# A change to a kernel

A Trainium2 kernel in raw Bass. Each change is traced through the code before it is run; then its result is given, and at the end why.

## The inputs

From the reference program:

~~~python
D_MODEL = 2048
BATCH = 1
SEQ = 256
DEPTH = 1
CONV_CH = 1024
CONV_K = 31
N_HEADS = 8
QK_NOPE = 128
QK_ROPE = 64
V_HEAD = 128
QK_HEAD = QK_NOPE + QK_ROPE
Q_LORA = 768
KV_LORA = 512
ATTN_CH = N_HEADS * V_HEAD
MIX_WIDTH = CONV_CH + ATTN_CH
IN_COLS = 2 * CONV_CH + Q_LORA + KV_LORA + QK_ROPE
ROPE_THETA = 10000.0
Q_BLOCK = 128
D_FF = ((8 * D_MODEL // 3 + 255) // 256) * 256
EPS = 1e-6
HEAD_DIM = 128
N_GDN_HEADS = 8
N_MOBA_HEADS = 8
GDN_WIDTH = N_GDN_HEADS * HEAD_DIM
MOBA_WIDTH = N_MOBA_HEADS * HEAD_DIM
MIX_WIDTH_2 = GDN_WIDTH + MOBA_WIDTH
IN_PROJ_WIDTH = 4 * GDN_WIDTH + 2 * N_GDN_HEADS + 3 * MOBA_WIDTH
GDN_CONV = 4
GDN_CHUNK = 64
MOBA_BLOCK = 256
MOBA_TOPK = 3
MOBA_Q_CHUNK = 64
REL_BUCKETS = 32
REL_MAX_DIST = 128
MEM_LEN = 256
N_XATTN_HEADS = 4
XATTN_WIDTH = N_XATTN_HEADS * HEAD_DIM
D_FF_2 = 5632
FFN_CONV = 3
NEG = -1e30
_drawn_inputs = setup_inputs
def setup_inputs(seed=0):
    out = dict(first_inputs(seed))
    for name, value in second_inputs(seed + 1).items():
        if name != "x":
            out[name + "_2"] = value
    return out
def setup_inputs(seed=0):
    import zlib
    import numpy as np
    out = dict(_drawn_inputs(seed))
    spreads = {}
    factors = {'conv_ln_b': 3.629,
     'mix_norm_g_2': 4.787,
     'gdn_norm_g_2': 8.0,
     'moba_norm_g_2': 23.018,
     'xattn_norm_g_2': 8.0,
     'mem_norm_g_2': 8.0,
     'ffn_norm_g_2': 6.32,
     'ffn_conv_b_2': 22.25,
     'final_norm_g_2': 8.026}
    for name, (base, spread) in spreads.items():
        noise = np.random.default_rng([zlib.crc32(name.encode()), seed]).standard_normal(out[name].shape)
        drawn = base * np.exp(spread * noise) if base else spread * noise
        out[name] = __import__('jax').numpy.asarray(drawn.astype(out[name].dtype))
    for name, factor in factors.items():
        out[name] = (out[name] * factor).astype(out[name].dtype)
    return out
~~~

## The kernel

This version passes the check below. Parts that the changes do not touch are left out, as marked.

~~~python
import math
from contextlib import ExitStack
import numpy as np
import concourse.bass as bass
from concourse import mybir
F32 = mybir.dt.float32
F32R = mybir.dt.float32r
I32 = mybir.dt.int32
ACT = mybir.ActivationFunctionType
ALU = mybir.AluOpType
AX = mybir.AxisListType
P = 128
T = 256
# ... lines 14 to 16 left out
EPS = 1e-6
H = 8
# ... lines 19 to 22 left out
CC = 8
# ... lines 24 to 33 left out
KB = 1024
# ... lines 35 to 77 left out
    def __init__(self, name, turns, groups, x, scale=None, form="wide", column=None):
        self.name, self.turns, self.groups, self.x, self.scale = name, turns, groups, x, scale
# ... lines 80 to 83 left out
        self.sem, self.names, self.n = sem, names, 0
    def reach(self, ins, name):
        assert self.names[self.n] == name, (self.names[self.n], name)
        self.n += 1
        ins.then_inc(self.sem, 1)
    def wait(self, eng, name):
        eng.wait_ge(self.sem, self.names.index(name) + 1)
class Chain:
    def __init__(self, sem):
        self.sem, self.n = sem, 0
    def step(self, ins):
        self.n += 1
        ins.then_inc(self.sem, 1)
    def sync(self, eng):
        eng.wait_ge(self.sem, self.n)
    def link(self, eng, ins):
        self.step(ins)
        self.sync(eng)
def build(nc, A, out):
    with ExitStack() as ctx:
        def sem(name):
            return ctx.enter_context(nc.semaphore(name))
        base = (nc.sbuf_base + 31) // 32 * 32
        def sb(name, shape, dt=F32, at=None):
            return nc.alloc_sbuf_tensor_at(name, shape, dt, offset=at)
        top = [base]
        def room(nbytes):
            a = top[0]
            top[0] += (nbytes + 31) // 32 * 32
            assert top[0] <= nc.sbuf_usable_end, (top[0], nc.sbuf_usable_end)
            return a
# ... lines 115 to 122 left out
        a_ar = room(88 * KB)
        h2 = sb("h2", [P, FC, 2, T], F32R, a_ar)
        ar = sb("ar", [P, 88, T], F32, a_ar)
        cols = sb("cols", [P, NCOL], F32, room(4 * NCOL))
        ident = sb("ident_s", [P, P], F32, room(4 * P))
        ones = sb("ones", [P, P], F32, room(4 * P))
        a_half = room(4 * KB)
        half = sb("half", [P, 4, T], F32, a_half)
# ... lines 131 to 133 left out
        rs_x = sb("rs_x", [P, T], F32, room(KB))
        a_ssq = room(4 * KB)
        ssq = sb("ssq", [P, 4, T], F32, a_ssq)
        st_y = sb("st_y", [P, T], F32, room(KB))
        st_v = sb("st_v", [P, T], F32, room(KB))
        small = sb("small", [P, 2, 64], F32, room(512))
        rs_col = sb("rs_col", [P, 3, TT], F32, room(32))
        def col(name, k=0, n=1, rows=P):
            b, size = COLUMNS[name]
            return cols[0:rows, b + k:b + k + n]
        ps = ctx.enter_context(nc.psum_tensor("ps", [P, 8, W], F32))
# ... lines 145 to 153 left out
        ZA, ZZ, BA, ZB, VN2 = 0, 0, 32, 33, 49
        RQK, RBETA, RG = 85, 86, 87
# ... lines 156 to 169 left out
        masks = sb("masks_s", [P, 8, P], F32, a_ssq)
# ... lines 171 to 173 left out
        def w_cols(w, at, width):
            v = w.rearrange("(c p) n -> p c n", p=P)
            return lambda i, k0, kn: [(slice(0, kn), slice(0, width), v[:, k0:k0 + kn, at:at + width])]
        def w_loop(w, at, step=W):
            v = w.rearrange("(c p) n -> p c n", p=P)
            return lambda i, k0, kn: [(slice(0, kn), slice(0, W), v[:, k0:k0 + kn, bass.ds(i * step + at, W)])]
        def w_heads(w, per, h0, n, off, width):
# ... lines 181 to 186 stand in the diff
        def attn_first(src, p0):
            return lambda i, k0, kn: src(i, (p0 + k0 + 8) % DC, kn)
# ... lines 189 to 201 left out
        GEMMS = [
# ... lines 203 to 219 left out
            Gemm("ffn", 11, [group(w_loop(A["w_gate"], 0), 4, kind="gate"),
                             group(w_loop(A["w_up"], 0), 4, kind="up")], x2c, rs_x),
# ... lines 222 to 228 stand in the diff
                             [group(w_cols(A["w_in_2"], 4112 + (4 + k) * W, W), 4, out=(ar, VN2 + 2 * k, H // 2), kind="v") for k in range(2)] +
                             [group(w_cols(A["w_in_2"], 3072 + k * W, W), 4, out=(ar, ZZ + 4 * k, 0)) for k in range(2)],
                 x2c, rs_x, form="narrow", column=1),
# ... lines 232 to 262 left out
                g.per_unit += [len(gr["at"])] * (2 * gr["tiles"])
# ... lines 264 to 353 left out
        def pair(gr, b):
            M = len(gr["at"])
# ... lines 356 to 367 left out
        def evict_act(act, g, i, gr):
            e = g.e0 + gr["e"] + i * g.ops
            M = len(gr["at"])
# ... lines 371 to 568 left out
        def chunk(where, first, step, i, n=None):
# ... lines 570 to 574 left out
        def bc(v, n):
            return (v if isinstance(v, bass.AP) else v[:]).unsqueeze(1).to_broadcast([P, n, T]) if n > 1 else (v if isinstance(v, bass.AP) else v[:]).unsqueeze(1)
# ... lines 577 to 580 left out
        def ahead(eng, split, evict, g, between=None, filler=None):
# ... lines 582 to 615 left out
        def multiply(pe, g, *stats, between=None, filler=None, at=FIRST + 1):
            def body(i, first=0, last=g.units):
                for u in range(first, last):
# ... lines 619 to 647 left out
                    for m, c0 in enumerate(gr["at"]):
# ... lines 649 to 651 left out
                        if gr["form"] == "wide":
                            bank = ps[:, gr["banks"] + m, :]
# ... lines 654 to 676 left out
            if stats:
                between = (at, sums)
# ... lines 679 to 701 left out
                with pe.Fori(1, g.turns) as i:
                    body(i)
# ... lines 704 to 710 stand in the diff
                            ("ffn2", 4), ("final", 4)]:
            STATS[name] = (len(STATS), sum(p - (n in TAIL) for n, (_, _, p) in STATS.items()), parts)
# ... lines 713 to 718 left out
        squares = sem("squares")
        summed, folded = sem("summed"), sem("folded")
        st_sum = sem("st_sum")
        st_var = sem("st_var")
# ... lines 723 to 725 left out
        st_done = sem("st_done")
# ... lines 727 to 731 left out
        sq_buf = [gate, up]
# ... lines 733 to 754 left out
        def prep_act(act, name, src, gain, ready=None, square=None, after=None, c0=0, count=None):
            off, n, first = PREPS[name]
            x2 = PREP_TO.get(name, x2_)
            if after:
                act.wait_ge(products, AHEAD_P + G[after].p0 + G[after].turns * G[after].products)
            for c in range(c0, c0 + (count or n)):
                if ready:
                    act.wait_ge(*ready(c))
                if gain is None:
                    ins = nc.scalar.activation(x2[:, first + c, 0, :], src(c), ACT.Copy)
                else:
                    ins = nc.scalar.activation(x2[:, first + c, 0, :], src(c), ACT.Copy,
                                               scale=gain(c))
                ins.then_inc(x_hi, 1)
                if square and (c % 4 == 3 or c == n - 1):
                    square_act(act, square, c // 4, src, c - c // 4 * 4 + 1)
        def prep_dve(dve, name, src, gain, square=None, c0=0, count=None):
            off, n, first = PREPS[name]
            x2 = PREP_TO.get(name, x2_)
            for c in range(c0, c0 + (count or n)):
                dve.wait_ge(x_hi, off + c + 1)
                hi = x2[:, first + c, 0, :].bitcast(F32)
                if gain is None:
                    ins = nc.vector.tensor_tensor(x2[:, first + c, 1, :], src(c), hi, ALU.subtract)
                else:
                    ins = nc.vector.scalar_tensor_tensor(x2[:, first + c, 1, :], src(c), gain(c), hi,
                                                         ALU.mult, ALU.subtract)
                ins.then_inc(x_lo, 1)
                if square and (c % 4 == 3 or c == n - 1):
                    reduce_dve(dve, square, c // 4, c - c // 4 * 4 + 1)
        def prep_steps_act(act, name, src, gain, ready, after=None, first=None):
# ... lines 786 to 794 left out
        def square_act(act, name, k, src, n, ready=None):
            _, before, _ = STATS[name]
            if before + k - 1 > 0:
                act.wait_ge(summed, before + max(0, k - 1))
            if k == 0 and earlier(name) and earlier(name)[-1][0] in TAIL:
                act.wait_ge(st_sum, STATS[name][0])
            if ready:
                act.wait_ge(*ready(4 * k + n - 1))
            nc.scalar.activation(sq_buf[k % 2][:, 0:n, :], span(src, 4 * k, n), ACT.Square).then_inc(squares, 1)
# ... lines 804 to 813 left out
        def span(src, c, n):
            return src.whole[:, src.first + c:src.first + c + n, :]
        def reduce_dve(dve, name, k, n, src=None):
            r, before, _ = STATS[name]
            if src is None:
                dve.wait_ge(squares, squares_before(name) + k + 1)
                view = sq_buf[k % 2][:, 0:n, :]
            else:
                view = span(src, 4 * k, n)
            if k == 0 and r:
                dve.wait_ge(st_sum, r - (name == "kv"))
            at = SUM_AT.get(name, 0) + k
            if src is None and n == 4:
                fold_dve(dve, ssq[:, at:at + 1, :], view, folds_before(name) + k + 1)
                return
            nc.vector.tensor_reduce(ssq[:, at, :], view.rearrange("p c t -> p t c"), AX.X, ALU.add)\
                .then_inc(summed, 1)
        def earlier(name):
            return [(n, p) for n, (r, _, p) in STATS.items() if r < STATS[name][0]]
# ... lines 833 to 842 stand in the diff
            if r:
                pe.wait_ge(st_done, r)
            for name in names:
                _, before, parts = STATS[name]
                pe.wait_ge(summed, before + parts)
                for k in range(parts):
                    ins = nc.tensor.matmul(sum_out(name), ones[:], ssq[:, SUM_AT.get(name, 0) + k, :],
                                           start=(k == 0), stop=(k == parts - 1))
            ins.then_inc(st_sum, len(names))
        def sum_rows(pe, name):
            r, before, parts = STATS[name]
            pe.wait_ge(st_done, r)
            pe.wait_ge(summed, before + parts - 1)
            for k in range(parts - 1):
                nc.tensor.matmul(sum_out(name), ones[:], ssq[:, k, :], start=(k == 0), stop=False)
        def sum_quarter(pe, name, k):
            r, _, parts = STATS[name]
            if k == 0:
                pe.wait_ge(st_done, r)
            pe.wait_ge(sq_half, list(STREAM_STAT.values()).index(name) + 1)
            for c in range(4):
                if c == 2:
                    pe.wait_ge(squares, squares_before(name) + k + 1)
                ins = nc.tensor.matmul(sum_out(name), ones[:], sq_buf[k % 2][:, c, :],
                                       start=(k == 0 and c == 0), stop=(k == parts - 1 and c == 3))
            ins.then_inc(st_sum if k == parts - 1 else summed, 1)
        def sum_mixed(pe, name):
            r, before, parts = STATS[name]
            pe.wait_ge(st_done, r)
            pe.wait_ge(squares, squares_before(name) + parts)
            for c in range(4):
                nc.tensor.matmul(sum_out(name), ones[:], sq_buf[(parts - 1) % 2][:, c, :], start=(c == 0), stop=False)
            pe.wait_ge(summed, before + parts - 1)
            for k in range(parts - 1):
                ins = nc.tensor.matmul(sum_out(name), ones[:], ssq[:, k, :], start=False, stop=(k == parts - 2))
            ins.then_inc(st_sum, 1)
        LN_EXP = "natural_log_exp_and_others"
# ... lines 880 to 885 stand in the diff
                act.wait_ge(st_sum, r + 1)
# ... lines 887 to 904 stand in the diff
                v, y = var_of(name)
                newton(dve, v, y, norm(name)[1]).then_inc(st_done, 1)
                dve.wait_ge(st_done, r + 1)
        def newton(dve, v, y, dst):
            dve_chain.link(dve, nc.vector.scalar_tensor_tensor(v, v, -0.5, y, ALU.mult, ALU.mult))
            dve_chain.link(dve, nc.vector.tensor_tensor(v, v, y, ALU.mult))
            return nc.vector.scalar_tensor_tensor(dst, v, 1.5, y, ALU.add, ALU.mult)
        act_chain = Chain(sem("act_chain"))
        dve_chain = Chain(sem("dve_chain"))
# ... lines 914 to 917 left out
        def gain_of(name):
            return lambda c: col(name, c)
# ... lines 920 to 929 left out
        C1, C2 = 6.28125, 0.0019350051879882812
# ... lines 931 to 936 stand in the diff
            rope.wait(dve, "ang")
# ... lines 938 to 951 left out
            dve_chain.link(dve, nc.vector.tensor_scalar(tmp_c, tmp_c, PI, -PI, ALU.min, ALU.max))
# ... lines 953 to 959 stand in the diff
            pe.wait_ge(evicted, G["w_out"].e0)
# ... lines 961 to 1008 left out
        diag_done, conv_pe = sem("diag_done"), sem("conv_pe")
        def diag(k, s):
            return diag_x2[k][:, s, :] if s < DG else diag_ar[k][:, s - DG, :]
        def diag_steps(act):
            act.wait_ge(products, AHEAD_P + G["uq"].p0)
            act.wait_ge(aux_loaded, 16 * N_AUX)
            for k, c in enumerate((CC - 1, CV)):
                for s in range(CONV_K):
                    nc.scalar.activation(diag(k, s), ident[:], ACT.Copy,
                                         scale=col("conv_w", c * CONV_K + CONV_K - 1 - s)).then_inc(diag_done, 1)
# ... lines 1019 to 1050 left out
        o_summed, o_kept = sem("o_summed"), sem("o_kept")
# ... lines 1052 to 1146 left out
        def attn_bias(dve, a, h):
# ... lines 1148 to 1153 left out
            bank = ps[:, 4 + n % 2, 0:w0 + w1]
            if a.bias:
                ins = nc.vector.scalar_tensor_tensor(s, bank, a.scale, a.bias(h), ALU.mult, ALU.add)
# ... lines 1157 to 1187 left out
        hn_sq, hn_rows, hn_root = sem("hn_sq"), sem("hn_rows"), sem("hn_root")
        hn_var = sem("hn_var")
        hn_done, hn_spread, hn_used = sem("hn_done"), sem("hn_spread"), sem("hn_used")
# ... lines 1191 to 1193 left out
        def headnorm_squares(act, src, sq, r):
            nc.scalar.activation(sq(r), span(src, 8 * r, 8), ACT.Square).then_inc(hn_sq, 1)
        def headnorm_root(act, name):
# ... lines 1197 to 1210 stand in the diff
                if h % 8 == 7:
                    yield
            p0 = SPREADS[name]
            pe.wait_ge(hn_done, k + 1)
            for hp in range(n // 2):
                if hp >= 4:
                    pe.wait_ge(hn_used, p0 + hp - 3)
                for hh in range(2):
                    last = spread(4 + hp % 4, hh, rows, 2 * hp + hh)
                last.then_inc(hn_spread, 1)
# ... lines 1221 to 1236 stand in the diff
                dve.wait_ge(hn_spread, p0 + hp + 1)
                v2 = span(src, 2 * hp, 2).rearrange("p c t -> p (c t)")
                if extra and hp < 4:
                    ins = nc.vector.scalar_tensor_tensor(v2, v2, extra, ps[:, 4 + hp % 4, :], ALU.mult, ALU.mult)
                else:
                    ins = nc.vector.tensor_tensor(v2, v2, ps[:, 4 + hp % 4, :], ALU.mult)
# ... lines 1243 to 1246 left out
        def rel_pool(pool):
            pool.wait_ge(products, AHEAD_P + G["qkv_a"].p0)
            column_pool(pool, 1, rs_x, "mix2")
            pool.dma_start(masks[:], A["masks"]).then_inc(mask_in, 16)
            pool.dma_start(rel_hot[:], A["hot"]).then_inc(rel_in, 16)
            pool.dma_start(rel_neg[:], A["hot_neg"]).then_inc(rel_in, 16)
            pool.dma_start(rel_b[:], A["rel_bias_2"]).then_inc(rel_in, 16)
# ... lines 1254 to 1281 left out
        def idle(n):
            for _ in range(n):
                yield
        def gconv_taps(dve, b):
# ... lines 1286 to 1289 left out
            for s in range(GDN_K):
                if s:
                    dve.wait_ge(gc_tap, b * 15 + 4 * s)
                for m in range(4):
# ... lines 1294 to 1298 left out
                    else:
                        if s == GDN_K - 1 and m == 3:
                            dve.wait_ge(gc_tap, b * 15 + 15)
                        ins = nc.vector.scalar_tensor_tensor(y[:, s:T], u[:, 0:T - s], w, y[:, s:T],
# ... lines 1303 to 1348 left out
            return t[:, base:base + 4, :].rearrange("p c t -> p (c t)").rearrange("p (n k) -> p n k", k=P)
        bb_ = [half_prob(BB0), half_prob(0, half)]
# ... lines 1351 to 1360 stand in the diff
        eg_nat = small[:, 1, 0:16]
        def part(v, s):
# ... lines 1363 to 1369 left out
        gt = Milestones(sem("gdn_pe"), ["g_nat", "G_row", "nat", "kk0", "G_rows0", "G_rows1", "b_rows0", "kk1", "b_rows1",
# ... lines 1371 to 1373 left out
        gs = Milestones(sem("gdn_act"), ["beta", "ea", "e", "l", "x0", "x1", "qdec0", "dt0", "qdec1", "dt1", "vb0", "k0", "T00", "T01"] +
                        [f"{x}{l}{s}" for l in levels for x in ("W", "T") if (l, x) != (LV - 1, "T") for s in range(2)] +
                        ["u", "wT", "S1", "o"])
        gv = Milestones(sem("gdn_dve"), ["ya", "ny", "ab", "m", "sp", "g", "g_nat", "G_row", "nat", "gd", "dt0", "nk", "dt1",
                                         "at0a", "at0", "at1a", "at1", "qk0", "qk1", "vb1", "U00", "U01", "k1", "qd"] +
# ... lines 1379 to 1384 stand in the diff
            pool.wait_ge(mask_in, 16)
            for s in range(2):
# ... lines 1387 to 1394 left out
            for l in levels:
                if l < LV - 1:
                    for s in range(2):
                        gt.wait(pool, f"W{l}{s}")
                        level(l + 1, s)
        def mixer_dve(dve):
            tt, ts = nc.vector.tensor_tensor, nc.vector.tensor_scalar
# ... lines 1402 to 1413 left out
            yield
            next(l2)
# ... lines 1416 to 1423 stand in the diff
            gv.reach(tt(sp_t, sp_v, sp_y, ALU.max), "ab")
            gv.reach(ts(sp_v, sp_v, 0.0, None, ALU.max), "m")
# ... lines 1426 to 1428 left out
            yield
            gs.wait(dve, "l")
# ... lines 1431 to 1445 stand in the diff
            dve_chain.link(dve, nc.vector.tensor_copy(b_nat, ps[:, 7, 32:64].rearrange("p (c k) -> p c k", c=2)))
            gv.reach(nc.vector.tensor_copy(gl_nat, ps[:, 7, 64:80]), "nat")
            gv.wait(dve, "nat")
            gv.reach(tt(gl_nat, gl_nat, G_nat[:, 0, :], ALU.subtract), "gd")
            yield
            def decays(s):
                gt.wait(dve, f"G_rows{s}")
# ... lines 1453 to 1462 left out
            gs.wait(dve, "x1")
# ... lines 1464 to 1524 left out
        def gated(dve, s):
# ... lines 1526 to 1528 left out
            nc.vector.tensor_tensor(o, o, ar[:, ZZ + 4 * s:ZZ + 4 * s + 4, :], ALU.mult).then_inc(applied, 1)
            apply.n += 1
            dve.wait_ge(applied, apply.n)
# ... lines 1532 to 1535 left out
        def mixer_act(act):
            nc_a = nc.scalar.activation
            a = ATTN["moba"]
            copy = lambda out, src: nc_a(out, src, ACT.Copy)
            gconv_silu(act, 4)
# ... lines 1541 to 1552 stand in the diff
            act.preload_act_table_set("natural_log")
            gs.reach(nc_a(sp_t, sp_t, ACT.Ln, bias=1.0), "l")
# ... lines 1555 to 1559 left out
            def decayed(s):
                gt.wait(act, f"G_rows{s}")
# ... lines 1562 to 1643 left out
        def mixer_pe(pe, hn):
            mm, tr = nc.tensor.matmul, nc.tensor.transpose
# ... lines 1646 to 1657 left out
                next(l2)
                yield
# ... lines 1660 to 1680 stand in the diff
                gt.reach(last, f"{name}{s}")
            def rows_over(row, first, s, name):
                for h in range(4 * s, 4 * s + 4):
                    last = spread(6 + h // 2 - 2 * s, h % 2, row, first + h)
                gt.reach(last, f"{name}{s}")
# ... lines 1686 to 1705 stand in the diff
            gv.wait(pe, "at1")
            grams(6, 1, q_of, "qk")
# ... lines 1708 to 1716 left out
            gs.wait(pe, "vb0")
# ... lines 1718 to 1799 left out
                attn_weigh(pe, a, h)
                yield
# ... lines 1802 to 1853 stand in the diff
            refine(dve, "ln")
# ... lines 1855 to 1861 left out
            yield
# ... lines 1863 to 1875 stand in the diff
                    next(taps, None)
# ... lines 1877 to 1879 left out
        def apply(dve, src, n, first=0):
            v = span(src, first, n)
            nc.vector.tensor_tensor(v, v, bc(st_y, n), ALU.mult).then_inc(applied, 1)
            apply.n += 1
            dve.wait_ge(applied, apply.n)
        apply.n = 0
        ADDS = 6
# ... lines 1887 to 1893 stand in the diff
            sp.dma_start(cols[:, 0:DC], A["cols"][:, 0:DC]).then_inc(cols_first, 16)
# ... lines 1895 to 1897 left out
        def _(pool):
# ... lines 1899 to 1905 stand in the diff
            pool.dma_start(pos_i[:], A["positions"].partition_broadcast(P).rearrange("a b t -> a (b t)")).then_inc(aux_loaded, 16)
            pool.dma_start(causal[:], A["causal"]).then_inc(aux_loaded, 16)
            pool.dma_start(rope_m[:], A["rope_m"]).then_inc(aux_loaded, 16)
# ... lines 1909 to 1911 left out
            gt.wait(pool, f"W{LV - 1}1")
            gp.wait(pool, f"B{LV - 1}1")
            rel_back_pool(pool)
            gt.wait(pool, "o")
            pool.wait_ge(biased, 2 * H)
            pool.dma_start(ar[:, MEM:MEM + DC, :], A["mem"]).then_inc(mem_in, 16)
            column_pool(pool, 2, rs_x, "mem")
        def norm(name):
            return {"x": (D, rs_x[:]), "q": (768, rs_x[:]), "kv": (512, rs_kv), "mean": (1024, None),
                    "ln": (1024, st_y[:]), "conv": (1024, st_y[:]), "attn": (1024, st_y[:]), "mix": (D, st_y[:]),
                    "ffn": (D, rs_x[:]), "ff": (D, st_y[:]), "mix2": (D, rs_x[:]), "mem": (D, rs_x[:]),
                    "xq": (D, rs_x[:]), "ffn2": (D, rs_x[:]), "final": (D, st_y[:])}[name]
        def root(act, name):
            root_act(act, name, norm(name)[0])
        def refine(dve, name):
            refine_dve(dve, name)
# ... lines 1928 to 1935 left out
        u_src, attn_src, q_src, kv_src = source(ar, Z1), source(ar, O1), source(ar, Z1 + 16), source(ar, Z1 + 22)
# ... lines 1937 to 1939 left out
        def _(act):
# ... lines 1941 to 1965 left out
            ahead_("ukv")
# ... lines 1967 to 1978 stand in the diff
            ahead_("ffn")
# ... lines 1980 to 2023 left out
        def _(dve):
# ... lines 2025 to 2030 left out
            def add_norm(name, src, prep, pgain, g):
# ... lines 2032 to 2038 left out
                def low(c0, n):
# ... lines 2040 to 2072 left out
            run_("ukv", filler)
            ahead_("w_out")
# ... lines 2075 to 2086 stand in the diff
            ahead_("ffn")
            add_norm("mix", mix_out, "ffn", "pre_ffn", G["ffn"])
# ... lines 2089 to 2127 left out
                nc.vector.scalar_tensor_tensor(tx[:, c, :], xt[:, c, :], col("final", c), st_y[:],
                                               ALU.mult, ALU.mult).then_inc(out_ready, 1)
        @block.tensor
        def _(pe):
# ... lines 2132 to 2138 left out
            conv = long_conv_pe(pe)
# ... lines 2140 to 2142 left out
            for _ in range(5):
                next(conv)
# ... lines 2145 to 2152 stand in the diff
            multiply(pe, G["qkv_a"], "mix2", at=DC // 2)
            hn = headnorm_pe(pe, "moba", H, moba_sq, rows_hn)
# ... lines 2155 to 2158 left out
            pe.wait_ge(st_done, STATS["xq"][0] + 1)
            attention_pe(pe, ATTN["cross"], [lambda e: e.wait_ge(*groups_out("xq")()), lambda e: e.wait_ge(*all_evicted("xkv")())])
            multiply(pe, G["xo"])
            pe.wait_ge(o_kept, 2 * H + XH)
# ... lines 2163 to 2168 left out
    return np.ascontiguousarray(v.reshape(-1, P).T)
def layout(inputs):
# ... lines 2171 to 2177 stand in the diff
           "conv_ln_g": "conv_ln_g", "conv_ln_b": "conv_ln_b", "conv_out": "conv_out_norm",
           "attn_out": "attn_out_norm", "post_mix": "post_mix_norm", "pre_ffn": "pre_ffn_norm",
# ... lines 2180 to 2182 left out
    parts = {k: _chunks(a[v]) for k, v in vec.items()}
# ... lines 2184 to 2189 left out
    for k, (_, n) in COLUMNS.items():
# ... lines 2191 to 2208 left out
~~~

## The check

Each version is built for the chip and then run in the instruction-level simulator with its race detector on. The run must end, and the outputs must be finite and agree with the reference within bounds. A version can fail by a data race, a semaphore race, a deadlock, NaN or inf, wrong values, a read of memory that it has not written, or a refusal by the build. The simulator fills memory that was never written with NaN and refuses most reads of bytes that still belong to an earlier tile. The race detector takes semaphore waits and drains, with what follows from them, as order. Queue order serves between TensorE's matmuls and transposes, except in the row-tile case below; on another engine it does not order a compute instruction's write after an earlier compute instruction's read, whatever the distance. It also counts as data races, when nothing orders them, two engines on one PSUM bank and 32-partition quadrant, reads included; two matmuls from different row tiles of one tiling mode into one bank and quadrant; and two Pool instructions in which different Q7 cores both read or both write the same 16 partitions, the cores being counted from each operand's start partition. A wait on an engine's compute instruction covers its earlier compute instructions. Most reads of SBUF or PSUM bytes last written under another tensor's name are refused, padding included.

## Change 1, to the kernel above

~~~diff
--- before.py
+++ after.py
@@ -181,6 +181,10 @@
             v = w.rearrange("(c p) (h d) -> p c h d", p=P, d=per)
             return lambda i, k0, kn: [
                 (k, slice(0, n * width), v[:, k0 + k, h0:h0 + n, off:off + width]) for k in range(kn)]
+        def w_twice(w, at, shift):
+            v = w.rearrange("(c p) n -> p c n", p=P)
+            return lambda i, k0, kn: [(slice(0, kn), slice(b, b + n), v[:, k0:k0 + kn, at:at + n])
+                                      for b, n in ((0, shift), (shift, P - shift))]
         FULL = [0, 128, 256, 384]
         def group(src, tiles, kc=KC, at=FULL, out=None, kind="z", parts=1, p0=0, banks=None):
             return dict(src=src, tiles=tiles, kc=kc, at=at, out=out, kind=kind, parts=parts, p0=p0, banks=banks)
@@ -222,7 +226,7 @@
             Gemm("down", 2, [group(w_loop(A["w_down"], 0, 1024), 11, out=(tx, 16, 8), kind="sum"),
                              group(w_loop(A["w_down"], 512, 1024), 11, out=(tx, 20, 8), kind="sum")], h2c),
             Gemm("qkv_a", 1, [group(w_cols(A["w_in_2"], W * c, W), 4, out=(ar, ZA + 4 * c, 0)) for c in range(2)] +
-                             [group(w_cols(A["w_in_2"], 4096, 128), 4, at=[0], out=(ar, BA, 0))] +
+                             [group(w_twice(A["w_in_2"], 4096, 32), 4, at=[0], out=(ar, BA, 0), parts=2)] +
                              [group(w_cols(A["w_in_2"], W * c, W), 4, out=(ar, ZA + 4 * c, 0)) for c in range(2, 6)],
                  x2c, rs_x),
             Gemm("mix2b", 1, [group(w_cols(A["w_in_2"], 4112 + k * W, W), 4, out=(ar, ZB + 4 * k, 0)) for k in (0, 2, 1, 3)] +
@@ -704,7 +708,7 @@
             if filler:
                 finish(filler)
         MIXED = {"ffn", "mix2"}
-        TAIL = MIXED | {"mix", "ff", "final"}
+        TAIL = MIXED | {"attn", "mix", "ff", "final"}
         STATS = {}
         for name, parts in [("x", 4), ("q", 2), ("kv", 1), ("attn", 2), ("mean", 2), ("ln", 2), ("conv", 2),
                             ("mix", 4), ("ffn", 4), ("ff", 4), ("mix2", 4), ("mem", 4), ("xq", 4),
@@ -833,10 +837,10 @@
         def squares_before(name):
             return sum(p for n, p in earlier(name) if n != "mean")
         SUM_AT = {"kv": 2, "mean": 2}
-        SUM_BANK = {name: 3 if name in ("q", "kv", "mix", "ff", "mix2", "final") else 7 for name in STATS}
+        SUM_BANK = {name: 1 if name == "attn" else 6 if name == "mean" else 3 if name in ("q", "kv", "mix", "ff", "mix2", "final") else 7 for name in STATS}
         POST_GAIN = {"mix": "post_mix", "ff": "post_ffn"}
         def sum_out(name):
-            c = T if name in ("kv", "mean") else 0
+            c = T if name == "kv" else 0
             return ps[:, SUM_BANK[name], c:c + T]
         def sum_pe(pe, *names):
             r = STATS[names[0]][0]
@@ -880,6 +884,17 @@
         VAR_AT = {"kv": (rs_kv, ar[:, 56, :])}
         def var_of(name):
             return VAR_AT.get(name, (st_v[:], st_y[:]))
+        attn_sq = sem("attn_sq")
+        def sum_attn(pe):
+            r, before, _ = STATS["attn"]
+            pe.wait_ge(st_done, r)
+            pe.wait_ge(summed, before + 1)
+            nc.tensor.matmul(sum_out("attn"), ones[:], ssq[:, 0, :], start=True, stop=False)
+            pe.wait_ge(attn_sq, 1)
+            for c in range(3):
+                nc.tensor.matmul(sum_out("attn"), ones[:], sq_buf[1][:, c, :], start=False, stop=False)
+            pe.wait_ge(squares, squares_before("attn") + 2)
+            nc.tensor.matmul(sum_out("attn"), ones[:], sq_buf[1][:, 3, :], start=False, stop=True).then_inc(st_sum, 1)
         def root_act(act, name, n):
             r = STATS[name][0]
             if name == "mean":
@@ -887,18 +902,23 @@
                 nc.scalar.activation(rs_x[:], sum_out(name), ACT.Copy, scale=1.0 / n).then_inc(st_root, 1)
                 return
             v, y = var_of(name)
-            act.preload_act_table_set(LN_EXP)
+            if name != "attn":
+                act.preload_act_table_set(LN_EXP)
             act.wait_ge(st_var, roots_before(name) + 1)
             act_chain.link(act, nc.scalar.activation(y, v, ACT.Ln))
             nc.scalar.activation(y, y, ACT.Exp, scale=-0.5).then_inc(st_root, 1)
         def roots_before(name):
             r = STATS[name][0]
             return r - (r > STATS["mean"][0])
-        def refine_dve(dve, *names):
+        def variance_dve(dve, name):
+            dve.wait_ge(st_sum, STATS[name][0] + 1)
+            nc.vector.tensor_scalar(var_of(name)[0], sum_out(name), 1.0 / norm(name)[0], EPS, ALU.mult, ALU.add)\
+                .then_inc(st_var, 1)
+        def refine_dve(dve, *names, between=None):
             for name in names:
-                n, _ = norm(name)
-                dve.wait_ge(st_sum, STATS[name][0] + 1)
-                nc.vector.tensor_scalar(var_of(name)[0], sum_out(name), 1.0 / n, EPS, ALU.mult, ALU.add).then_inc(st_var, 1)
+                variance_dve(dve, name)
+            if between:
+                between()
             for name in names:
                 r = STATS[name][0]
                 dve.wait_ge(st_root, r + 1)
@@ -931,6 +951,7 @@
         C3 = 2 * math.pi - C1 - C2
         def rope_tables_dve(dve):
             dve.wait_ge(aux_loaded, 16 * N_AUX)
+            dve_chain.step(nc.vector.tensor_tensor(sel[:], ident[0:48, 0:16], ident[0:48, 32:48], ALU.add))
             rope.reach(nc.vector.tensor_copy(tmp_r, pos_i[:]), "f")
             rope.wait(dve, "f")
             rope.reach(nc.vector.tensor_scalar(ang, tmp_r, col("inv_freq"), None, ALU.mult), "ang")
@@ -953,7 +974,7 @@
             rope.reach(nc.vector.tensor_scalar(tmp_r, tmp_r, PI, -PI, ALU.min, ALU.max), "s2")
         def rope_tables_act(act):
             rope.wait(act, "s2")
-            act.wait_ge(dve_chain.sem, 1)
+            act.wait_ge(dve_chain.sem, 2)
             rope_s.reach(nc.scalar.activation(ar[:, SIN, :], tmp_r, ACT.Sin), "sin")
             rope_s.reach(nc.scalar.activation(ar[:, COS, :], tmp_c, ACT.Sin), "cos")
         def rope_pe(pe):
@@ -1197,14 +1218,14 @@
             k = HN_AT[name]
             act.preload_act_table_set(LN_EXP)
             act.wait_ge(hn_var, k + 1)
-            act_chain.link(act, nc.scalar.activation(st_y[0:16, :], st_v[0:16, :], ACT.Ln))
-            nc.scalar.activation(st_y[0:16, :], st_y[0:16, :], ACT.Exp, scale=-0.5).then_inc(hn_root, 1)
+            act_chain.link(act, nc.scalar.activation(st_y[0:48, :], st_v[0:48, :], ACT.Ln))
+            nc.scalar.activation(st_y[0:48, :], st_y[0:48, :], ACT.Exp, scale=-0.5).then_inc(hn_root, 1)
         def headnorm_pe(pe, name, n, sq, rows):
             k, s0 = HN_AT[name], HN_SQ[name]
             for h in range(n):
                 if h % 8 == 0:
                     pe.wait_ge(hn_sq, s0 + h // 8 + 1)
-                last = nc.tensor.matmul(ps[0:16, 7, 0:T], zsel[:, 15 - h:31 - h], sq(h // 8)[:, h % 8, :],
+                last = nc.tensor.matmul(ps[0:48, 7, 0:T], zsel[:, 15 - h:63 - h], sq(h // 8)[:, h % 8, :],
                                         start=(h == 0), stop=(h == n - 1))
                 if h == n - 1:
                     last.then_inc(hn_rows, 1)
@@ -1221,16 +1242,21 @@
                 if hp % 2:
                     yield
         def spread(bank, hh, rows, h):
-            return nc.tensor.matmul(ps[:, bank, hh * T:(hh + 1) * T], ident[0:16, h:h + 1].to_broadcast([16, P]),
+            return nc.tensor.matmul(ps[:, bank, hh * T:(hh + 1) * T], sel[:, h:h + 1].to_broadcast([48, P]),
                                     rows, start=True, stop=True)
+        def two_parts(dve, rows, v, v_lo):
+            dve_chain.link(dve, nc.vector.tensor_copy(rows, v))
+            low = rows[32:48, :]
+            return nc.vector.tensor_tensor(low, v_lo, low.bitcast(F32), ALU.subtract)
         def headnorm_dve(dve, name, src, n, scale, rows, extra=None):
             k = HN_AT[name]
             dve.wait_ge(hn_rows, k + 1)
-            v, y = st_v[0:16, :], st_y[0:16, :]
-            nc.vector.tensor_scalar(v, ps[0:16, 7, 0:T], scale, EPS, ALU.mult, ALU.add).then_inc(hn_var, 1)
+            v, y = st_v[0:48, :], st_y[0:48, :]
+            nc.vector.tensor_scalar(v, ps[0:48, 7, 0:T], scale, EPS, ALU.mult, ALU.add).then_inc(hn_var, 1)
             yield
             dve.wait_ge(hn_root, k + 1)
-            newton(dve, v, y, rows).then_inc(hn_done, 1)
+            dve_chain.link(dve, newton(dve, v, y, y))
+            two_parts(dve, rows, y, st_y[32:48, :]).then_inc(hn_done, 1)
             yield
             p0 = SPREADS[name]
             for hp in range(n // 2):
@@ -1351,10 +1377,11 @@
         wt_, s1_ = bb_
         qdec_ = half_prob(TM)
         qd_ = ar[:, ZA:ZA + 8, P:T]
-        sp_v, sp_y, sp_t = (half[0:16, k, :] for k in range(3))
-        row_b, row_g = ar[0:16, RBETA, :], ar[0:16, RG, :]
-        rows_hn = ar[0:16, RQK, :]
-        g_nat = small[:, :, 16:32]
+        sp_v, sp_y, sp_t = (half[0:48, k, :] for k in range(3))
+        row_b, row_g = half[0:48, 3, :], half[0:48, 1, :]
+        rows_r = sb("rows_r", [48, 3, T], F32R, a_ar + RQK * KB)
+        rows_hn, rows_b, rows_g = (rows_r[:, k, :] for k in range(3))
+        g_nat = st_v[:, 0:96].rearrange("p (c k) -> p c k", c=2)
         G_nat = small[:, :, 32:48]
         b_nat = small[:, :, 48:64]
         gl_nat = small[:, 0, 0:16]
@@ -1379,6 +1406,7 @@
                         [f"U{l}{s}" for l in levels for s in range(2)] + ["vnew"])
         gp = Milestones(sem("gdn_pool"), ["B00", "B01", "qk0", "qk1"] + [f"B{l}{s}" for l in levels for s in range(2)])
         z_act = sem("z_act")
+        parts_done = sem("parts_done")
         def gdn_pool(pool):
             def level(l, s):
                 gp.reach(nc.gpsimd.tensor_tensor(bb_[s], part(at_, s), mask(l, NP // 2), ALU.mult), f"B{l}{s}")
@@ -1416,8 +1444,8 @@
             next(taps)
             finish(taps)
             yield
-            ba = ar[0:16, BA, :]
-            gv.reach(ts(sp_v, ba, col("dt_bias", rows=16), None, ALU.add), "ya")
+            ba = ar[0:48, BA, :]
+            gv.reach(ts(sp_v, ba, col("dt_bias", rows=48), None, ALU.add), "ya")
             gv.wait(dve, "ya")
             gv.reach(ts(sp_y, sp_v, -1.0, None, ALU.mult), "ny")
             gv.wait(dve, "ny")
@@ -1431,15 +1459,19 @@
             gv.wait(dve, "m")
             gv.reach(tt(sp_v, sp_v, sp_t, ALU.add), "sp")
             gv.wait(dve, "sp")
-            gv.reach(ts(sp_v, sp_v, small[0:16, 0, 0:1], -1.0, ALU.mult, ALU.mult), "g")
+            gv.reach(ts(sp_v, sp_v, small[0:48, 0, 0:1], -1.0, ALU.mult, ALU.mult), "g")
             next(l2)
             finish(l2)
             yield
+            gs.wait(dve, "beta")
+            two_parts(dve, rows_b, row_b, half[32:48, 3, :]).then_inc(parts_done, 1)
             gt.wait(dve, "g_nat")
-            gv.reach(nc.vector.tensor_copy(g_nat, ps[:, 7, 0:32].rearrange("p (c k) -> p c k", c=2)), "g_nat")
+            gv.reach(nc.vector.tensor_copy(g_nat, ps[:, 7, 0:96].rearrange("p (c k) -> p c k", c=2)), "g_nat")
             yield
             gt.wait(dve, "G_row")
-            gv.reach(nc.vector.tensor_copy(row_g, ps[0:16, 6, 0:T]), "G_row")
+            gv.reach(nc.vector.tensor_copy(row_g, ps[0:48, 6, 0:T]), "G_row")
+            gv.wait(dve, "G_row")
+            two_parts(dve, rows_g, row_g, half[32:48, 1, :]).then_inc(parts_done, 1)
             yield
             gt.wait(dve, "nat")
             dve_chain.link(dve, nc.vector.tensor_copy(G_nat, ps[:, 7, 0:32].rearrange("p (c k) -> p c k", c=2)))
@@ -1541,12 +1573,12 @@
             yield
             headnorm_root(act, "l2")
             yield
-            gs.reach(nc_a(row_b, ar[0:16, BA, :], ACT.Sigmoid), "beta")
+            gs.reach(nc_a(row_b, ar[0:48, BA, :], ACT.Sigmoid), "beta")
             yield
             yield
             gconv_silu(act, 5)
             yield
-            gs.reach(nc_a(small[0:16, 0, 0:1], col("a_log", rows=16), ACT.Exp), "ea")
+            gs.reach(nc_a(small[0:48, 0, 0:1], col("a_log", rows=48), ACT.Exp), "ea")
             gv.wait(act, "ab")
             gs.reach(nc_a(sp_t, sp_t, ACT.Exp, scale=-1.0), "e")
             gs.wait(act, "e")
@@ -1660,21 +1692,21 @@
             gv.wait(pe, "g")
             pe.wait_ge(hn_used, 8)
             for c in range(2):
-                last = tr(ps[:, 7, 16 * c:16 * c + 16], sp_v[:, c * P:(c + 1) * P], ident[0:16, 0:16])
+                last = tr(ps[:, 7, 48 * c:48 * c + 48], sp_v[:, c * P:(c + 1) * P], ident[0:48, 0:48])
             gt.reach(last, "g_nat")
             yield
             gv.wait(pe, "g_nat")
             pe.wait_ge(mask_in, 16)
             for c in range(2):
-                last = mm(ps[0:16, 6, c * P:(c + 1) * P], g_nat[:, c, :], masks[:, 7, :], start=True, stop=True)
+                last = mm(ps[0:48, 6, c * P:(c + 1) * P], g_nat[:, c, :], masks[:, 7, :], start=True, stop=True)
             gt.reach(last, "G_row")
             yield
             gv.wait(pe, "G_row")
             gs.wait(pe, "beta")
             for k, row in enumerate((row_g, row_b)):
                 for c in range(2):
-                    tr(ps[:, 7, 32 * k + 16 * c:32 * k + 16 * c + 16], row[:, c * P:(c + 1) * P], ident[0:16, 0:16])
-            gt.reach(mm(ps[:, 7, 64:80], ones[:], g_nat[:, 0, :], start=True, stop=True), "nat")
+                    tr(ps[:, 7, 32 * k + 16 * c:32 * k + 16 * c + 16], row[0:16, c * P:(c + 1) * P], ident[0:16, 0:16])
+            gt.reach(mm(ps[:, 7, 64:80], ones[:], g_nat[:, 0, 0:16], start=True, stop=True), "nat")
             def grams(bank, s, right, name):
                 for n in half_of(s):
                     last = mm(pb(bank, 2)[:, n - 8 * s, :], k_of(n // 2, n % 2), right(n // 2, n % 2), start=True, stop=True)
@@ -1686,20 +1718,21 @@
             grams(4, 0, k_of, "kk")
             yield
             gv.wait(pe, "nat")
-            rows_over(row_g, 8, 0, "G_rows")
+            pe.wait_ge(parts_done, 2)
+            rows_over(rows_g, 8, 0, "G_rows")
             yield
             gv.wait(pe, "dt0")
             gs.wait(pe, "qdec0")
-            rows_over(row_g, 8, 1, "G_rows")
+            rows_over(rows_g, 8, 1, "G_rows")
             yield
             gv.wait(pe, "dt1")
             gs.wait(pe, "qdec1")
-            rows_over(row_b, 0, 0, "b_rows")
+            rows_over(rows_b, 0, 0, "b_rows")
             yield
             gv.wait(pe, "at0a")
             grams(4, 1, k_of, "kk")
             gv.wait(pe, "at0")
-            rows_over(row_b, 0, 1, "b_rows")
+            rows_over(rows_b, 0, 1, "b_rows")
             yield
             gv.wait(pe, "at1a")
             grams(4, 0, q_of, "qk")
@@ -1802,52 +1835,52 @@
             yield
             next(hn)
             yield
+        centered = sem("centered")
         def conv_norms_pe(pe):
-            yield from idle(3)
+            yield from idle(2)
             sum_pe(pe, "ln")
             yield from idle(5)
             sum_pe(pe, "conv")
             yield
         def conv_norms_act(act):
+            mean_done = [(centered, 1), (st_done, STATS["mean"][0] + 1)]
             for k in range(2):
-                square_act(act, "ln", k, u_src, 4, lambda c: (st_done, STATS["mean"][0] + 1))
-            yield
+                square_act(act, "ln", k, u_src, 4, lambda c: mean_done[k])
             yield
             root(act, "ln")
-            yield
+            yield from idle(2)
             for k in range(2):
-                yield
                 act.wait_ge(applied, 3 + k)
                 for c in range(4 * k, 4 * k + 4):
                     nc.scalar.activation(ar[:, Z1 + c, :], ar[:, Z1 + c, :], ACT.Silu, bias=col("conv_ln_b", c),
                                          scale=col("conv_ln_g", c)).then_inc(ln_out, 1)
                 square_act(act, "conv", k, u_src, 4, lambda c: (ln_out, c + 1))
-            yield from idle(2)
+                yield
+            yield
             root(act, "conv")
             yield
-            act.wait_ge(conv_pe, 2)
-            prep_act(act, "conv", u_src, gain_of("conv_out"), lambda c: (applied, 5 if c < 2 else 6))
-            yield
-        def mean_folds(dve):
-            for k in range(2):
-                y = span(u_src, 4 * k, 4)
-                v = half[:, 2 * k:2 * k + 2, :]
-                dve_chain.link(dve, nc.vector.tensor_tensor(v, y[:, 0:2, :], y[:, 2:4, :], ALU.add))
-                nc.vector.tensor_tensor(ssq[:, 2 + k, :], v[:, 0, :], v[:, 1, :], ALU.add).then_inc(summed, 1)
-        def conv_sums_dve(dve):
+            prep_act(act, "conv", u_src, gain_of("conv_out"), lambda c: (applied, 5 if c < 2 else 6), None, None, 0, 4)
+            yield
+            prep_act(act, "conv", u_src, gain_of("conv_out"), lambda c: (applied, 6), None, None, 4, 4)
+            yield
+        def mean_fold(dve, k):
+            y = span(u_src, 4 * k, 4)
+            v = half[:, 2 * k:2 * k + 2, :]
+            dve_chain.link(dve, nc.vector.tensor_tensor(v, y[:, 0:2, :], y[:, 2:4, :], ALU.add))
+            nc.vector.tensor_tensor(ssq[:, 2 + k, :], v[:, 0, :], v[:, 1, :], ALU.add).then_inc(summed, 1)
+        def conv_out_dve(dve):
             dve.wait_ge(conv_pe, 2)
             for c in range(CV, CC):
                 nc.vector.tensor_scalar(ar[:, Z1 + c, :], ps[:, 2 + c - CV, 0:T], col("conv_b", c), None, ALU.add)\
                     .then_inc(tap1, 1)
             dve.wait_ge(tap1, CV * CONV_K + CC - CV)
-            mean_folds(dve)
         def conv_norms_dve(dve):
             r = STATS["mean"][0]
             dve.wait_ge(st_root, r + 1)
-            nc.vector.tensor_tensor(span(u_src, 0, CC), span(u_src, 0, CC), bc(rs_x, CC), ALU.subtract)\
-                .then_inc(st_done, 1)
+            for k, done in enumerate((centered, st_done)):
+                v = span(u_src, 4 * k, 4)
+                nc.vector.tensor_tensor(v, v, bc(rs_x, 4), ALU.subtract).then_inc(done, 1)
             dve.wait_ge(st_done, r + 1)
-            yield
             for k in range(2):
                 reduce_dve(dve, "ln", k, 4)
             yield
@@ -1863,13 +1896,20 @@
             refine(dve, "conv")
             yield
             apply(dve, u_src, 2)
+            prep_dve(dve, "conv", u_src, gain_of("conv_out"), None, 0, 2)
             apply(dve, u_src, 6, 2)
-            prep_dve(dve, "conv", u_src, gain_of("conv_out"))
+            prep_dve(dve, "conv", u_src, gain_of("conv_out"), None, 2, 2)
+            yield
+            prep_dve(dve, "conv", u_src, gain_of("conv_out"), None, 4, 4)
             yield
         def attn_squares_act(act):
             yield from idle(4)
             square_act(act, "attn", 0, attn_src, 4, lambda c: (o_kept, c + 1))
-            yield from idle(4)
+            yield from idle(2)
+            nc.scalar.activation(sq_buf[1][:, 0:3, :], span(attn_src, 4, 3), ACT.Square).then_inc(attn_sq, 1)
+            yield
+            nc.scalar.activation(sq_buf[1][:, 3:4, :], span(attn_src, 7, 1), ACT.Square).then_inc(squares, 1)
+            yield
         def attention_rest_dve(dve, taps):
             for h in range(H):
                 for _ in range(3):
@@ -1887,7 +1927,8 @@
         block = ctx.enter_context(nc.Block())
         N_AUX = 4
         mem_in, out_done, start_v, start_p = sem("mem_in"), sem("out_done"), sem("start_v"), sem("start_p")
-        zsel = sb("zsel", [P, 32], F32, room(128))
+        zsel = sb("zsel", [P, 64], F32, room(256))
+        sel = sb("sel", [48, 16], F32R, room(64))
         applied, ln_out, x_added, out_ready = sem("applied"), sem("ln_out"), sem("x_added"), sem("out_ready")
         @block.sync
         def _(sp):
@@ -1899,7 +1940,7 @@
             pool.memset(ones[:], 1.0).then_inc(start_p, 1)
             pool.memset(zsel[:], 0.0).then_inc(start_p, 1)
             pool.wait_ge(start_p, 2)
-            pool.memset(zsel[:, 15:16], 1.0).then_inc(start_p, 1)
+            pool.memset(zsel[:, 15:48:32], 1.0).then_inc(start_p, 1)
             pool.wait_ge(xt_loaded[-1], 16)
             pool.dma_start(cols[:, DC:NCOL], A["cols"][:, DC:NCOL]).then_inc(cols_loaded, 16)
             pool.dma_start(ident[:], A["ident"]).then_inc(aux_loaded, 16)
@@ -1967,12 +2008,13 @@
             run_("ukv", filler)
             ahead_("w_out")
             finish(filler)
+            act.preload_act_table_set(LN_EXP)
             attention_act(act, ATTN["latent"], attn_squares_act(act))
-            square_act(act, "attn", 1, attn_src, 4, lambda c: (o_kept, c + 1))
             root(act, "attn")
+            act.wait_ge(conv_pe, 1)
+            prep_act(act, "attn", attn_src, gain_of("attn_out"), lambda c: (applied, 1), None, "ukv", 0, 2)
             root(act, "mean")
-            act.wait_ge(conv_pe, 1)
-            prep_act(act, "attn", attn_src, gain_of("attn_out"), lambda c: (applied, 1 if c < 2 else 2), None, "ukv")
+            prep_act(act, "attn", attn_src, gain_of("attn_out"), lambda c: (applied, 2), None, None, 2, 6)
             filler = conv_norms_act(act)
             next(filler)
             run_("w_out", filler)
@@ -2075,12 +2117,13 @@
             rope_dve(dve)
             attention_dve(dve, ATTN["latent"], attention_rest_dve(dve, filler))
             finish(filler)
-            conv_sums_dve(dve)
-            reduce_dve(dve, "attn", 1, 4)
-            refine(dve, "attn")
+            mean_fold(dve, 0)
+            conv_out_dve(dve)
+            refine_dve(dve, "attn", between=lambda: mean_fold(dve, 1))
             apply(dve, attn_src, 2)
+            prep_dve(dve, "attn", attn_src, gain_of("attn_out"), None, 0, 2)
             apply(dve, attn_src, 6, 2)
-            prep_dve(dve, "attn", attn_src, gain_of("attn_out"))
+            prep_dve(dve, "attn", attn_src, gain_of("attn_out"), None, 2, 6)
             filler = conv_norms_dve(dve)
             next(filler)
             run_("w_out", filler)
@@ -2145,8 +2188,8 @@
             attention_pe(pe, ATTN["latent"], [lambda e: e.wait_ge(*all_evicted("ukv")()), lambda e: e.wait_ge(*groups_out("ukv")()),
                                               lambda e: rope_o.wait(e, "k")], conv)
             finish(conv)
-            pe.wait_ge(summed, STATS["mean"][1] + STATS["mean"][2])
-            sum_pe(pe, "attn", "mean")
+            sum_attn(pe)
+            sum_pe(pe, "mean")
             multiply(pe, G["w_out"], filler=conv_norms_pe(pe))
             multiply(pe, G["ffn"], "ffn", at=DC // 2)
             multiply(pe, G["down"])
@@ -2171,7 +2214,8 @@
     a = {n: np.asarray(inputs[n]) for n in inputs}
     arrays = {n: a[n][0] if n in _DROP_LAYER else a[n] for n in _IN}
     taps = lambda w: np.ascontiguousarray(w.reshape(w.shape[0], -1, P).transpose(2, 1, 0)).reshape(P, -1)
-    heads = lambda v: np.concatenate([np.zeros(H, np.float32), v, np.zeros(P - 2 * H, np.float32)])[:, None]
+    zeros = lambda n: np.zeros(n, np.float32)
+    heads = lambda v: np.concatenate([zeros(H), v, zeros(2 * H), zeros(H), v, zeros(P - 6 * H)])[:, None]
     half = np.arange(P) % 32
     inv = (np.float32(10000.0) ** (-np.arange(0, 64, 2, dtype=np.float32) / np.float32(64))).astype(np.float32)
     vec = {"pre_mix": "pre_mix_norm", "q_norm": "q_norm", "kv_norm": "kv_norm", "conv_b": "conv_b",
~~~

### Trace

1. The hunks in order.
   - `w_twice` builds a 128-wide slab from two column runs. qkv_a's BA group uses it with parts=2.
   - `TAIL` gains "attn". `SUM_BANK` puts attn in PSUM bank 1 and mean in bank 6, and mean's column becomes 0.
   - `sum_attn` and semaphore `attn_sq` are new. `root_act` skips the preload for attn. `refine_dve` takes `between`.
   - `sel` is built in `rope_tables_dve`, and the ACT wait on `dve_chain` goes from 1 to 2.
   - The headnorm uses 48 rows, with `spread` over `sel` and `two_parts`.
   - The row buffers move: `row_b` and `row_g` to `half`, `rows_r` to ar rows 85 to 87, `g_nat` to `st_v`. `parts_done` is new.
   - The GDN row code in DVE, ACT and PE goes to 48 partitions.
   - Conv norms are split with `centered`, `mean_fold` and partial preps.
   - `attn_squares_act` squares heads 4 to 6, then head 7.
   - `zsel` widens to 64 columns. The ACT, DVE and PE bodies are reordered. `heads` gets a second copy at row 32.

2. `w_twice` with at=4096, shift=32. The pairs are (0,32) and (32,96). Slab columns 0:32 take 4096:4128 and columns 32:128 take 4096:4192. Output rows 0 to 15 and 32 to 47 hold the same 16 values, and rows 16 to 31 hold finite other columns. The list has two entries and parts=2. `heads` totals 8+8+16+8+8+80 = 128, with v at rows 8 and 40. This is consistent.

3. Selection. `zsel[:, 15:48:32]` sets columns 15 and 47. For h=0 the slice 15:63 puts ones at 0 and 32; for h=7 the slice 8:56 gives 7 and 39; for h=15 the slice 0:48 gives 15 and 47. `sel` row p, column h is 1 for p=h or p=h+32. `rows_over(..., 8, ...)` reaches columns 8 to 15 of 16. The rows in between are multiplied by zero and are finite (EPS roots, or projected values).

4. `two_parts` copies v into F32R rows, links, then writes `v_lo - low` into rows 32:48. Both SBUF inputs start at partition 32, so one quadrant. `newton(dve, v, y, y)` is elementwise in place and linked before the copy. `sel` takes one more `dve_chain` step ahead of the tmp_c clamp, and ACT's new wait is one higher. `ident` is covered by `aux_loaded`, where N_AUX=4.

5. Could `g_nat` in `st_v` clash with the l2 headnorm? `finish(l2)` precedes the copy, and newton's reads are linked. PE reads `g_nat` for "G_row" and "nat", and DVE waits for both. Columns 0:96 match the two 48-wide transposes. `row_g` reuses the slot of `sp_y`, whose last reader, the "ab" operation, is followed by `gv.wait(dve, "sp")`. PE's `pe.wait_ge(parts_done, 2)` needs both increments, each carried by the final low-part write. `rows_r` is written and read under its own name. These places close.

6. Semaphore counts for the statistics. `before` is x 0, q 4, kv 6, attn 7, mean 8 (attn counts 2-1), ln 10, conv 12. attn's first reduction gives summed 8, the two mean folds give 9 and 10. `sum_attn` waits `before + 1` = 8, and `sum_pe(pe, "mean")` waits 10. Squares still rise twice for attn, and `sum_attn` waits for the second. No count is short. The body of `folds_before` is left out.

7. Is there a cycle around the mean? ACT does root attn, waits conv_pe 1, prepares chunks 0 and 1 after applied 1, then root mean. DVE does the attn variance, `mean_fold(dve, 1)`, refine, apply (1), then prep 0 and 1. PE's mean sum needs st_done from attn and summed 10, both of which DVE gives before it needs x_hi. There is no cycle. Conv: applied 5 precedes prep 0 and 1, and applied 6 the rest.

8. ln's squares overwrite `sq_buf[1]`, which `sum_attn` reads. ln k=0 waits `centered` 1, issued by DVE after st_root of mean, which ACT gives after PE's mean sum. Every attn sum matmul is earlier on PE. That closes. The split centering covers chunks 0 to 3 under `centered` and 4 to 7 under st_done, matching `mean_done[k]`.

9. `attn_squares_act`. The first square keeps its guard: `square_act(act, "attn", 0, attn_src, 4, lambda c: (o_kept, c + 1))` waits o_kept ≥ 4. The removed call for k=1 carried the same lambda and so waited o_kept ≥ 8 before reading heads 4 to 7. Its replacement is
   `nc.scalar.activation(sq_buf[1][:, 0:3, :], span(attn_src, 4, 3), ACT.Square).then_inc(attn_sq, 1)`
   followed after a yield by the same over `span(attn_src, 7, 1)`. Neither has a wait. Heads 4, 5, 6 need o_kept 7 and head 7 needs o_kept 8.

10. Does the place in the generator order them? Resumes 1 to 4 are idle, resume 5 does the first square with its wait for 4, resume 6 is idle, resume 7 squares heads 4 to 6, and resume 8 squares head 7. The last explicit wait before resume 7 covers only four heads. If another engine stores the head outputs, nothing printed holds ACT back. If ACT stores them itself, issue order still is not completion: the Trainium skill's Bank and VectorE pages give cases, a ScalarE accumulator output used by the next operation among them, where a same-engine read after write is stale without a semaphore. The body of `attention_act` and the o_kept increments are left out, so an inner wait cannot be excluded, but none is shown.

11. Correction to the citation in step 10: the stale ScalarE accumulator case stands on the skill's VectorE page alone.

12. Two neighbouring accesses. `sum_attn` starts in bank 1 after summed 8, which covers only the first four heads; the earlier readers of bank 1 are in left-out lines. `mean_fold(dve, 0)` now runs before `dve.wait_ge(tap1, ...)`, directly after `finish(filler)`, and reads u_src chunks 0 to 3 which the taps wrote; the waits in the tap generator are left out. Both lost a later, stronger wait and stay open, in the same class as step 9.

13. Weighing. The row and split-precision work, the counts and the wait cycles hold. The riskiest access is ACT's reading of heads 4 to 7 with the o_kept wait dropped, while the parallel first square still keeps it. The expected first failure is an unordered read against the write of those head outputs, reported as a data race.

Verdict before the run: it fails with a data race (chance of passing: 23 in 100).

### Result

The version failed with a data race.

~~~text
RaceCondition: Single-core race (core 0)
READ(ar_56) without proper synchronization with prior op WRITE(ar_56) which is Activation instruction #252, but this READ is only synchronized with Activation instructions through #251.
Prior Instruction I-1342 : ACT Activation wait:S[o_summed]>=7 out=[dt.float32@ar_56_set+19968:[[22528, 128], [1, 256]]] in=[dt.float32@ps_set+3584:[[4096, 128], [1, 256]], 0, 1, 0] func=ActivationFunctionType.Copy  update:S[o_kept]++1
Current Instruction I-1343 : ACT Activation out=[dt.float32@up_62_set:[[1024, 128], [1, 768]]] in=[dt.float32@ar_56_set+19456:[[22528, 128], [1, 768]], 0, 1, 0] func=ActivationFunctionType.Square  update:S[attn_sq]++1
~~~

## Trying a fix

Step 9 found this. Current instruction I-1343 squares heads 4 to 6 into `sq_buf[1]` and adds to `attn_sq`, with no wait. Its input, offset 19456 for 768 elements, is ar rows 76 to 78; I-1342, the ACT copy after `o_summed` 7, writes row 78 (19968) and adds to `o_kept`. Head 7 has the same slip, and step 12's `mean_fold(dve, 0)` is mended too.

~~~diff
--- before.py
+++ after.py
@@ -1907,6 +1907,8 @@
             square_act(act, "attn", 0, attn_src, 4, lambda c: (o_kept, c + 1))
             yield from idle(2)
+            act.wait_ge(o_kept, 7)
             nc.scalar.activation(sq_buf[1][:, 0:3, :], span(attn_src, 4, 3), ACT.Square).then_inc(attn_sq, 1)
             yield
+            act.wait_ge(o_kept, 8)
             nc.scalar.activation(sq_buf[1][:, 3:4, :], span(attn_src, 7, 1), ACT.Square).then_inc(squares, 1)
             yield
@@ -2118,4 +2120,5 @@
             attention_dve(dve, ATTN["latent"], attention_rest_dve(dve, filler))
             finish(filler)
+            dve.wait_ge(tap1, CV * CONV_K)
             mean_fold(dve, 0)
             conv_out_dve(dve)
~~~

Counts 7 and 8 of `o_kept` cover the copies of heads 6 and 7, and I-1342 stands directly before the first square, so its wait can be met. Head 7's copy likely precedes the last resume; otherwise ACT would deadlock on itself. The `tap1` count is the later total less the two conv additions, so it asks for nothing new. A fault in the many other moved accesses, bank 1 or `folds_before` among them, may still have been hidden. Chance of passing: 77 in 100.

The patched version passed the check.

The run confirms that the two `o_kept` waits order the squares after the head copies (not run on a chip), and they give up no part of the change. The `tap1` wait is added order that no message asked for. "is mended too" claims a fault that no run showed: the waits in the tap generator are left out, so that hunk was a guess. Neither it nor the wait for 8 was tested alone.

## Why change 1 failed

The rule is the message's: issue order on ACT does not order a read after a write. Before the change, the `square_act` call for k=1 protected all four heads by its wait for `o_kept` 8.

For the chip, the Trainium skill's VectorE page measures stale same-engine reads on VectorE and for a ScalarE accumulator output used as `scale`. A ScalarE copy followed by a square is a different pair, so harm here is unsettled.

The trace in hindsight. The forecast was right, and step 9 decided it. Step 10's resume count holds on recounting. It left open which engine stores the heads, since `attention_act` is left out; the message settles that ACT does, for head 6, and that no inner wait covered it. Step 10's "Bank and VectorE pages" is false, as step 11 says. Of step 12's two doubts, the patched version keeps `sum_attn` unchanged and passes, so the check does not object to it. The one about `mean_fold(dve, 0)` is not decided by these two runs: the patched version puts a `tap1` wait before it, and the failing one stopped at the race on ACT, whose message does not show whether DVE had come that far.

To carry over. When a helper call that carried a completion wait is split into inline instructions, give each piece the count its own last input needs, even if the same ScalarE queue wrote that input just before.
